# A change to a kernel

A Trainium2 kernel in raw Bass. Each change is traced through the code before it is run; then its result is given, and at the end why.

## The inputs

From the reference program:

~~~python
D_MODEL = 1024
BATCH = 1
SEQ = 512
DEPTH = 1
CHUNK = 64
D_MIX = D_MODEL
D_CONV = D_MIX // 2
CONV_WIDTH = 31
D_GLA_V = D_MIX - D_CONV
GLA_HEADS = 4
GLA_DV = D_GLA_V // GLA_HEADS
GLA_DK = GLA_DV // 2
D_GLA_K = GLA_HEADS * GLA_DK
GATE_RANK = 16
GATE_TAU = 16.0
SPLIT_SIZES = (D_CONV, D_CONV, D_GLA_K, D_GLA_K, D_GLA_V, D_GLA_V, GATE_RANK)
IN_COLS = sum(SPLIT_SIZES)
N_EXPERTS = 16
N_GROUPS = 4
EXPERTS_PER_GROUP = N_EXPERTS // N_GROUPS
TOP_K = 2
D_EXPERT = 704
EPS = 1e-6
kernel_name = 'hybrid_conv_gla_groupmoe_adaln_block'
_drawn_inputs = setup_inputs
def setup_inputs(seed: int = 0) -> dict:
    key = jax.random.key(seed)
    ks = jax.random.split(key, 24)
    f32 = jnp.float32
    nrm = lambda k, shape, s: jax.random.normal(k, shape, f32) * s
    return {
        'x': nrm(ks[0], (BATCH, SEQ, D_MODEL), 1.0),
        'c': nrm(ks[1], (BATCH, D_MODEL), 1.0),
        'w_ada': nrm(ks[2], (DEPTH, D_MODEL, 6 * D_MODEL), 0.3 * D_MODEL ** -0.5),
        'b_ada': nrm(ks[3], (DEPTH, 6 * D_MODEL), 0.05),
        'g_pre_mix': 1.0 + nrm(ks[4], (DEPTH, D_MODEL), 0.05),
        'g_post_mix': 1.0 + nrm(ks[5], (DEPTH, D_MODEL), 0.05),
        'g_pre_ffn': 1.0 + nrm(ks[6], (DEPTH, D_MODEL), 0.05),
        'g_post_ffn': 1.0 + nrm(ks[7], (DEPTH, D_MODEL), 0.05),
        'w_in': nrm(ks[8], (DEPTH, D_MODEL, IN_COLS), D_MODEL ** -0.5),
        'w_dw': nrm(ks[9], (DEPTH, CONV_WIDTH, D_CONV), CONV_WIDTH ** -0.5),
        'b_dw': nrm(ks[10], (DEPTH, D_CONV), 0.02),
        'conv_ln_g': 1.0 + nrm(ks[11], (DEPTH, D_CONV), 0.05),
        'conv_ln_b': nrm(ks[12], (DEPTH, D_CONV), 0.02),
        'w_gate_up': nrm(ks[13], (DEPTH, GATE_RANK, D_GLA_K), GATE_RANK ** -0.5),
        'b_gate': nrm(ks[14], (DEPTH, D_GLA_K), 0.1),
        'gla_norm_g': 1.0 + nrm(ks[15], (DEPTH, GLA_DV), 0.05),
        'w_out': nrm(ks[16], (DEPTH, D_MIX, D_MODEL), D_MIX ** -0.5),
        'w_router': nrm(ks[17], (D_MODEL, N_EXPERTS), D_MODEL ** -0.5),
        'b_router': nrm(ks[18], (N_EXPERTS,), 0.01),
        'w1': nrm(ks[19], (DEPTH, N_EXPERTS, D_MODEL, D_EXPERT), D_MODEL ** -0.5),
        'w3': nrm(ks[20], (DEPTH, N_EXPERTS, D_MODEL, D_EXPERT), D_MODEL ** -0.5),
        'w2': nrm(ks[21], (DEPTH, N_EXPERTS, D_EXPERT, D_MODEL), D_EXPERT ** -0.5),
    }
def setup_inputs(seed=0):
    import zlib
    import numpy as np
    out = dict(_drawn_inputs(seed))
    spreads = {}
    factors = {'g_post_ffn': 6.358,
     'b_dw': 5.876,
     'conv_ln_g': 3.377,
     'conv_ln_b': 4.726,
     'b_gate': 3.09,
     'gla_norm_g': 3.901}
    for name, (base, spread) in spreads.items():
        noise = np.random.default_rng([zlib.crc32(name.encode()), seed]).standard_normal(out[name].shape)
        drawn = base * np.exp(spread * noise) if base else spread * noise
        out[name] = __import__('jax').numpy.asarray(drawn.astype(out[name].dtype))
    for name, factor in factors.items():
        out[name] = (out[name] * factor).astype(out[name].dtype)
    return out
~~~

## The kernel

This version passes the check below. Parts that the changes do not touch are left out, as marked.

~~~python
import concourse.bass as bass
from concourse import mybir
P = 128
BANK = 512
T, D = 512, 1024
NT, KD = T // P, D // P
CONV, WIDTH = 512, 31
SHARED = 18
NC = CONV // P
HEADS, DK, DV, CHUNK = 4, 64, 128, 64
QK = HEADS * DK
NCH = T // CHUNK
RANK, TAU = 16, 16.0
SUMS = 4
UNIT = 256
EXPERTS, GROUPS, F = 16, 4, 704
FULL, LAST = F // P, F % P
F2 = F // 2
BLOCK = 128
ROUNDS = T // BLOCK
EPS = 1e-6
BIG = 1e30
def build(nc, x, c, w_ada, b_ada, g_pre_mix, g_post_mix, g_pre_ffn, g_post_ffn, w_in, w_dw, b_dw,
# ... lines 24 to 27 left out
    ALU, ACT, AX = mybir.AluOpType, mybir.ActivationFunctionType, mybir.AxisListType
    base = (nc.sbuf_base + 31) // 32 * 32
    def at(name, shape, dt, offset):
        return nc.alloc_sbuf_tensor_at(name, list(shape), dt, offset=base + 4 * offset).ap()
    PIECE = 2 * F
    RAW, SPLIT = 0, KD * PIECE + 6 * D
    KEEP = 2 * SPLIT
    raw13 = at("raw13", [P, KD, PIECE], f32, RAW)
# ... lines 36 to 51 left out
    hi13 = at("hi13", [P, 4, PIECE], f32r, SPLIT)
    lo13 = at("lo13", [P, 4, PIECE], f32r, SPLIT + 4 * PIECE)
# ... lines 54 to 63 left out
    ident = at("ident", [P, P], f32, o)
    ones = at("ones", [P, P], f32, o + 128)
    later = at("later", [P, P], f32, o + 256)
    w_r = at("w_r", [P, KD, EXPERTS], f32, o + 256)
    before = at("before", [P, P], bf16, o + 384)
    ones_b = at("ones_b", [P, P], bf16, o + 448)
    o += 512
    SMALLS = 344
# ... lines 72 to 108 left out
    h2T = at("h2T", [P, NT + 1, KD, P], f32, o)
    y_tmp = at("y_tmp", [P, D], f32, o + 2048)
    xe = at("xe", [P, D], f32, o)
    xeT = at("xeT", [P, KD, P], f32, o + 1024)
    x_hi = at("x_hi", [P, KD, P], f32r, o + 2048)
    x_lo = at("x_lo", [P, KD, P], f32r, o + 3072)
    o += 5120
# ... lines 116 to 122 left out
    he = at("he", [P, 6 * P], f32, o + 704)
# ... lines 124 to 134 left out
    psum = nc.alloc_psum_tensor("psum", [P, 8 * BANK], f32).ap()
    def bank(b, n=1):
        return psum[:, b * BANK:(b + n) * BANK]
    H1 = psum[:, 0:2 * BANK].rearrange("p (b n) -> p b n", b=2)[:, :, 0:F2]
    H3 = psum[:, 2 * BANK:4 * BANK].rearrange("p (b n) -> p b n", b=2)[:, :, 0:F2]
    TB, YB = 4, 6
    h2_rows = nc.dram_tensor("h2_rows", (T, D), f32).ap()
    token = nc.dram_tensor("token", (T * EXPERTS, 1), i32).ap()
    y_rows = nc.dram_tensor("y_rows", (T * EXPERTS, D), f32).ap()
# ... lines 144 to 153 left out
    def sem(name):
        return nc.alloc_semaphore(name)
# ... lines 156 to 171 left out
    tap_ok = [sem(f"tap_ok{j}") for j in range(NC)]
    TAPS = [WIDTH] * (NC - 1) + [WIDTH - SHARED]
# ... lines 174 to 176 left out
    y_mm, yss_ok, ystd_ok, x2_ok, x2ss_ok, x2std_ok, h2_ok = map(
        sem, ("y_mm", "yss_ok", "ystd_ok", "x2_ok", "x2ss_ok", "x2std_ok", "h2_ok"))
    h2T_up, h2T_a, h2T_v, logit_mm, exp_ok, exp_in, mask_ok, rank_mm, pos_ok = map(
        sem, ("h2T_up", "h2T_a", "h2T_v", "logit_mm", "exp_ok", "exp_in", "mask_ok", "rank_mm", "pos_ok"))
    ids_ok, picked, token_ok, scattered, rows_of_in, h2_out = map(sem, ("ids_ok", "picked", "token_ok", "scattered", "rows_of_in", "h2_out"))
# ... lines 182 to 185 left out
    raw2_in = [sem(f"raw2_in{i}") for i in range(3)]
    hi13_ok, lo13_ok, fed13, hi2_ok, lo2_ok, fed2 = map(
        sem, ("hi13_ok", "lo13_ok", "fed13", "hi2_ok", "lo2_ok", "fed2"))
    xe_in, xeT_up, xeT_ok, xhl_ok = map(sem, ("xe_in", "xeT_up", "xeT_ok", "xhl_ok"))
    silu_ok, he_ok, heT_up, hehi_ok, helo_ok = map(
        sem, ("silu_ok", "he_ok", "heT_up", "hehi_ok", "helo_ok"))
    ye_a, ye_v, ye_out = map(sem, ("ye_a", "ye_v", "ye_out"))
    back_in = [sem(f"back_in{i}") for i in range(NT)]
    f_okp, f_m1, f_mix, f_ss, f_std, f_r, f_ok, stored = map(sem, ("f_okp", "f_m1", "f_mix", "f_ss", "f_std", "f_r", "f_ok", "stored"))
    def reach(eng, s, value):
        if not isinstance(value, int) or value > 0:
            eng.wait_ge(s, value)
    def chain(eng, s):
        n = [0]
        def link(ins):
            ins.then_inc(s, 1)
            n[0] += 1
            eng.wait_ge(s, n[0])
        return link
    def most(eng):
        eng.wait_ge(pos_ok, 1)
        return eng.value_load(count[0:1, 0:1], min_val=0, max_val=T)
    V0 = 2 * CONV + 2 * QK
    G0 = V0 + HEADS * DV
    UNITS = ([("conv", j, (j * P, CONV + j * P)) for j in range(NC)]
             + [("kv", 0, (2 * CONV + QK,)), ("kv", 1, (V0,)), ("kv", 2, (V0 + UNIT,)), ("q", 0, (2 * CONV,)),
                ("g", 0, (G0,)), ("g", 1, (G0 + UNIT,))])
    NU = len(UNITS)
    LR0 = G0 + HEADS * DV
    PAIR = {("conv", 0): 0, ("conv", 1): 1, ("conv", 2): 2, ("conv", 3): 0, "lr": 1, ("kv", 0): 2, ("kv", 1): 0,
            ("kv", 2): 1, "z": 2, ("q", 0): 0, ("g", 0): 1, "later": 2, ("g", 1): 0}
    O_BANK = [4, 5, 0, 1]
    TILE = [0, 1, 3, 4]
    TERMS = {4: range(1, 4), 5: range(4, 7), 6: range(7, 11), 7: range(11, 15), 8: range(15, SHARED)}
    GLA_FIRST = [*range(NC, KD), *range(NC)]
    R = {}
# ... lines 222 to 227 left out
        R[name] = part
# ... lines 229 to 233 left out
    with block:
        @block.sync
        def _(sp):
# ... lines 237 to 240 left out
            def ada(b):
                if b >= 2:
                    sp.wait_ge(ada_summed, b - 1)
                sp.dma_start(ada_w[:, b % 2], w_ada_v[:, :, b * BANK:(b + 1) * BANK]).then_inc(ada_in[b % 2], 16)
            def unit(u):
                starts = UNITS[u][2]
                n = UNIT // len(starts)
                if u >= 2:
                    sp.wait_ge(wi_lo_ok, u - 1)
                for m, c0 in enumerate(starts):
                    sp.dma_start(w_i[:, u % 2, :, m * n:(m + 1) * n], w_in_v[:, :, c0:c0 + n]).then_inc(
                        wi_in[u % 2], 32 // len(starts))
# ... lines 253 to 267 left out
                unit(u)
            sp.wait_ge(ada_summed, 12)
            sp.dma_start(w_o, w_out[0].rearrange("(k p) n -> p k n", p=P)).then_inc(w_out_in, 16)
            def up(i, e):
                for g in range(4):
                    reach(sp, lo13_ok, KD * (i - 1) + 2 * (g + 1))
                    at_ = raw13[:, 2 * g:2 * g + 2]
                    sp.dma_start(at_[:, :, 0:F], w1_v[e, :, 2 * g:2 * g + 2, :]).then_inc(raw13_in[g], 16)
                    sp.dma_start(at_[:, :, F:], w3_v[e, :, 2 * g:2 * g + 2, :]).then_inc(raw13_in[g], 16)
            def down(i, e):
                for g in range(3):
                    reach(sp, lo2_ok, 6 * (i - 1) + 2 * (g + 1))
                    if g < 2:
                        sp.dma_start(raw2[:, 2 * g:2 * g + 2], w2_v[e, :, 2 * g:2 * g + 2, :]).then_inc(raw2_in[g], 32)
                    else:
                        sp.dma_start(raw2[:, 4], w2_v[e, :, 4, :]).then_inc(raw2_in[g], 16)
                        sp.dma_start(raw2[0:LAST, 5], w2[0, e, FULL * P:, :]).then_inc(raw2_in[g], 16)
# ... lines 285 to 296 left out
            def one_pass(i0):
                down(i0, 0)
                up(i0 + 1, 1)
                with sp.Fori(2, EXPERTS) as e:
                    up(i0 + e, e)
                    down(i0 + e - 1, e - 1)
                down(i0 + EXPERTS - 1, EXPERTS - 1)
            one_pass(0)
            over = most(sp)
            with sp.If(over > threshold):
# ... lines 307 to 310 left out
            for t in range(NT):
                sp.wait_ge(*((f_okp, t + 1) if t < 2 else (f_ok, t - 1)))
                sp.dma_start(out_v[:, t], result[:, t]).then_inc(stored, 16)
            sp.wait_ge(stored, 16 * NT)
        @block.gpsimd
        def _(gp):
            gp.iota(small["key"], pattern=[[-1, EXPERTS]], base=EXPERTS, channel_multiplier=0,
                    allow_small_or_imprecise_dtypes=True).then_inc(consts, 1)
            gp.iota(small["gkey"], pattern=[[-1, GROUPS]], base=GROUPS, channel_multiplier=0,
                    allow_small_or_imprecise_dtypes=True).then_inc(consts, 1)
# ... lines 321 to 347 left out
            def low(u):
                gp.wait_ge(wi_hi_ok, u + 1)
                gp.tensor_tensor(wi_lo[:, u % 2], w_i[:, u % 2], wi_hi[:, u % 2].bitcast(f32), ALU.subtract).then_inc(wi_lo_ok, 1)
                gp.wait_ge(wi_lo_ok, u + 1)
            def bias(r):
                gp.wait_ge(ada_summed, 5 + r)
                gp.wait_ge(bias_in, 32)
                row, s = slice(32 * (r % 4), 32 * (r % 4) + 1), r % SUMS
                gp.tensor_tensor(ada_sum[row, s], ada_sum[row, s], ada_bias[row, r // 4], ALU.add).then_inc(biased, 1)
                gp.wait_ge(biased, r + 1)
# ... lines 358 to 362 left out
            def added(tap):
                gp.wait_ge(*((first_tap, 1) if tap == 1 else (term_added, tap - 1)))
                gp.wait_ge(term_ok, tap)
                gp.tensor_tensor(conv[:, NC - 1], conv[:, NC - 1], term[:, tap % 2], ALU.add).then_inc(term_added, 1)
# ... lines 367 to 389 left out
            for n, k in enumerate(GLA_FIRST):
                gp.wait_ge(wo_hi_ok, n + 1)
                gp.tensor_tensor(wo_lo[:, k], w_o[:, k], wo_hi[:, k].bitcast(f32), ALU.subtract).then_inc(wo_lo_ok, 1)
                gp.wait_ge(wo_lo_ok, n + 1)
            gp.wait_ge(pos_ok, 1)
            gp.wait_ge(token_ok, 16)
            for t in range(NT):
                for k in range(2):
# ... lines 398 to 404 left out
            def load(i):
                reach(gp, xeT_up, i)
                column = rows_of[:, i:i + 1] if isinstance(i, int) else rows_of[:, bass.ds(i, 1)]
                gp.tensor_tensor(rows_now, column, no_row, ALU.add).then_inc(picked, 1)
                gp.wait_ge(picked, 2 * i + 1)
                gp.tensor_tensor(no_row, no_row, no_row, ALU.add).then_inc(picked, 1)
                gp.indirect_dma_start(out=xe, out_offset=None, in_=h2_rows,
                                      in_offset=bass.IndirectOffsetOnAxis(ap=rows_now, axis=0)).then_inc(xe_in, 16)
            def split_x(i):
                gp.wait_ge(xeT_ok, i + 1)
                reach(gp, fed13, KD * i)
                gp.tensor_tensor(x_hi, xeT, ones.unsqueeze(1).broadcast_to((P, KD, P)), ALU.mult).then_inc(xhl_ok, 1)
                gp.wait_ge(xhl_ok, 2 * i + 1)
                gp.tensor_tensor(x_lo, xeT, x_hi.bitcast(f32), ALU.subtract).then_inc(xhl_ok, 1)
            def store(i, r, e):
                gp.wait_ge(ye_a, i + 1)
                gp.wait_ge(ye_v, i + 1)
                gp.dma_start(y_rows_v[r, e], y_e).then_inc(ye_out, 16)
            def one_pass(i0, r):
                load(i0)
                split_x(i0)
                load(i0 + 1)
                split_x(i0 + 1)
                with gp.Fori(1, EXPERTS - 1) as e:
                    i = gp.snap(i0 + e)
                    load(i + 1)
                    split_x(i + 1)
                    store(i - 1, r, e - 1)
                for e in (EXPERTS - 2, EXPERTS - 1):
                    store(i0 + e, r, e)
            def gather(rounds):
                rows = y_rows[0:rounds * EXPERTS * BLOCK]
                for t in range(NT):
                    for k in range(2):
                        gp.indirect_dma_start(
                            out=back[:, t, k], out_offset=None, in_=rows,
                            in_offset=bass.IndirectOffsetOnAxis(ap=pos[:, 4 * k + t:4 * k + t + 1], axis=0)).then_inc(back_in[t], 16)
# ... lines 442 to 457 left out
        def _(act):
# ... lines 459 to 483 left out
            def high(u):
                act.wait_ge(wi_in[u % 2], 32 * (u // 2 + 1))
                if u >= 2:
                    act.wait_ge(unit_mm, u - 1)
                nc.scalar.activation(wi_hi[:, u % 2], w_i[:, u % 2], ACT.Copy).then_inc(wi_hi_ok, 1)
# ... lines 489 to 496 left out
            def term_of(tap):
                reach(act, term_added, tap - 2)
                nc.scalar.activation(term[:, tap % 2], uT[:, NC - 1, tap:tap + T], ACT.Copy,
                                     scale=dwT[:, NC - 1, tap:tap + 1]).then_inc(term_ok, 1)
# ... lines 501 to 559 left out
            def h2T_out(t):
                act.wait_ge(h2T_up, t + 1)
                nc.scalar.activation(h2T[:, TILE[t], 0:4].rearrange("p k n -> p (k n)"), bank(2 * t), ACT.Copy).then_inc(h2T_a, 1)
            for t in range(NT):
# ... lines 564 to 568 left out
                if t == NT - 1:
                    h2T_out(0)
                    h2T_out(1)
                act.wait_ge(x2_ok, 2 * t + 2)
                nc.scalar.activation(junk, x2[:, t], ACT.Square, accum_out=small["x2ss"][:, t:t + 1]).then_inc(x2ss_ok, 1)
                act.wait_ge(x2ss_ok, t + 1)
                nc.scalar.activation(small["x2std"][:, t:t + 1], small["x2ss"][:, t:t + 1], ACT.Sqrt, scale=1.0 / D,
                                     bias=small["eps"]).then_inc(x2std_ok, 1)
            h2T_out(NT - 2)
            h2T_out(NT - 1)
            act.wait_ge(exp_in, 1)
            nc.scalar.activation(R["p"], R["sh"], ACT.Exp).then_inc(exp_ok, 1)
            def split13(i, p):
                g = p // 2
                if p % 2 == 0:
                    act.wait_ge(raw13_in[g], 32 * (i + 1))
                reach(act, fed13, KD * i + p - 3)
                nc.scalar.activation(hi13[:, p % 4], raw13[:, p], ACT.Copy).then_inc(hi13_ok, 1)
            def split2(i, p):
                g = p // 2
                if p % 2 == 0:
                    act.wait_ge(raw2_in[g], 32 * (i + 1))
                reach(act, fed2, 6 * i + p - 2)
                n = P if p < FULL else LAST
                nc.scalar.activation(hi2[0:n, p % 3], raw2[0:n, p], ACT.Copy).then_inc(hi2_ok, 1)
            def silu(i):
                act.wait_ge(fed13, KD * (i + 1))
                reach(act, he_ok, i)
                nc.scalar.activation(s_act.rearrange("p (b n) -> p b n", b=2), H1, ACT.Silu).then_inc(silu_ok, 1)
            def x_out(i):
                act.wait_ge(xeT_up, i + 1)
                reach(act, xhl_ok, 2 * i)
                nc.scalar.activation(xeT.rearrange("p k n -> p (k n)"), bank(TB, 2), ACT.Copy).then_inc(xeT_ok, 1)
            def he_high(i):
                act.wait_ge(heT_up, i + 1)
                reach(act, fed2, 6 * i)
                nc.scalar.activation(he_hi.rearrange("p k n -> p (k n)"), bank(TB, 2)[:, 0:6 * P], ACT.Copy).then_inc(hehi_ok, 1)
            def y_out(i):
                act.wait_ge(fed2, 6 * (i + 1))
                reach(act, ye_out, 16 * i)
                nc.scalar.activation(y_e[:, 0:BANK], bank(YB), ACT.Copy).then_inc(ye_a, 1)
            def one_pass(i0):
                for p in range(4):
                    split13(i0, p)
                x_out(i0)
                for p in range(4, KD):
                    split13(i0, p)
                silu(i0)
                x_out(i0 + 1)
                for p in range(4):
                    split13(i0 + 1, p)
                he_high(i0)
                def body(i):
                    for p in range(4, KD):
                        split13(i, p)
                    for p in range(3):
                        split2(i - 1, p)
                    silu(i)
                    x_out(i + 1)
                    for p in range(3, 6):
                        split2(i - 1, p)
                    for p in range(4):
                        split13(i + 1, p)
                    y_out(i - 1)
                    he_high(i)
                body(i0 + 1)
                with act.Fori(2, EXPERTS - 1) as e:
                    body(act.snap(i0 + e))
                i = i0 + EXPERTS - 1
                for p in range(4, KD):
                    split13(i, p)
                for p in range(3):
                    split2(i - 1, p)
                silu(i)
                for p in range(3, 6):
                    split2(i - 1, p)
                for p in range(3):
                    split2(i, p)
                y_out(i - 1)
                he_high(i)
                for p in range(3, 6):
                    split2(i, p)
                y_out(i)
            act.wait_ge(y_mm, NT)
            act.wait_ge(x2_ok, 2 * NT)
            one_pass(0)
            over = most(act)
            with act.If(over > threshold):
                with act.Fori(1, ROUNDS) as r:
                    one_pass(act.snap(r * EXPERTS))
            def root(t):
                act.wait_ge(f_mix, t + 1)
                nc.scalar.activation(result[:, t], mixed[:, t], ACT.Square, accum_out=small["fss"][:, t:t + 1]).then_inc(f_ss, 1)
                act.wait_ge(f_ss, t + 1)
                nc.scalar.activation(small["fstd"][:, t:t + 1], small["fss"][:, t:t + 1], ACT.Sqrt, scale=1.0 / D,
                                     bias=small["eps"]).then_inc(f_std, 1)
            for t in range(NT):
                act.wait_ge(back_in[t], 32)
                nc.scalar.activation(mixed[:, t], back[:, t, 0], ACT.Copy, scale=small["wts"][:, t:t + 1]).then_inc(f_m1, 1)
                if t >= 1:
                    root(t - 1)
            root(NT - 1)
        @block.vector
        def _(dve):
# ... lines 673 to 679 left out
            def ada(b):
                dve.wait_ge(ada_in[b % 2], 16 * (b // 2 + 1))
                reach(dve, ada_mm, b - 3)
                s = ada_sum[:, b % SUMS]
                link(v.tensor_scalar(s, ada_w[:, b % 2, 0], small["csil"][:, 0:1], None, ALU.mult))
                for k in range(1, KD):
                    ins = v.scalar_tensor_tensor(out=s, in0=ada_w[:, b % 2, k], scalar=small["csil"][:, k:k + 1],
                                                 in1=s, op0=ALU.mult, op1=ALU.add)
                    if k < KD - 1:
                        link(ins)
                ins.then_inc(ada_summed, 1)
            def ada_row(r):
                dve.wait_ge(ada_mm, 5 + r)
                what, h = r // 2, slice(r % 2 * BANK, (r % 2 + 1) * BANK)
                b = bank(6 + r % 2)
                if r == 0:
                    dve.wait_ge(rows_in, 96)
                if what == 0:
                    v.tensor_tensor(gate1[:, h], b, gate1[:, h], ALU.mult).then_inc(ada_taken, 1)
                elif what == 1:
                    v.tensor_copy(shift2[:, h], b).then_inc(ada_taken, 1)
                elif what == 2:
                    v.scalar_tensor_tensor(out=scale2[:, h], in0=b, scalar=1.0, in1=scale2[:, h], op0=ALU.add,
                                           op1=ALU.mult).then_inc(ada_taken, 1)
                else:
                    v.tensor_tensor(gate2[:, h], b, gate2[:, h], ALU.mult).then_inc(ada_taken, 1)
# ... lines 706 to 715 left out
            def h_low(k):
                dve.wait_ge(hT_a, k + 1)
                v.tensor_tensor(hT_lo[:, k], h_tmp[:, k % 2], hT_hi[:, k].bitcast(f32), ALU.subtract).then_inc(hT_v, 1)
            for k in range(KD):
                dve.wait_ge(xT_up, k + 1)
# ... lines 721 to 727 left out
            def gated(j):
                dve.wait_ge(sig_ok, j + 1)
                v.tensor_tensor(uT[:, j, WIDTH - 1:], bank(2 * PAIR["conv", j]), sig[:, j % 2], ALU.mult).then_inc(u_ok, 1)
            def taps(chunks, first, unroll):
                def step(j, tap):
                    v.scalar_tensor_tensor(out=conv[:, j], in0=uT[:, j, bass.ds(tap, T)], scalar=dwT[:, j, bass.ds(tap, 1)],
                                           in1=conv[:, j], op0=ALU.mult, op1=ALU.add).then_inc(tap_ok[j], 1)
                for j in chunks:
                    if first == 0:
                        dve.wait_ge(u_ok, j + 1)
                        v.tensor_scalar(conv[:, j], uT[:, j, 0:T], dwT[:, j, 0:1], small["par"][:, 64 + j:65 + j], ALU.mult,
                                        ALU.add).then_inc(tap_ok[j], 1)
                    else:
                        step(j, first)
                assert (WIDTH - 1 - first) % unroll == 0
                with dve.Fori(0, (WIDTH - 1 - first) // unroll) as turn:
                    n = dve.snap(turn * unroll + 1)
                    for m in range(unroll):
                        for j in chunks:
                            dve.wait_ge(tap_ok[j], n + m)
                            step(j, n + (first + m))
            ada(4)
            ada(5)
# ... lines 751 to 763 left out
            gated(3)
            ada(11)
            ada_row(5)
            taps((0, 1), 0, 3)
            ada_row(6)
            ada_row(7)
            taps((2,), 0, 5)
            dve.wait_ge(decay_ok, 1)
            n_state = 0
            for n in range(NCH):
# ... lines 774 to 786 left out
            def y_low(n):
                k = GLA_FIRST[n]
                dve.wait_ge(yhi_ok, n + 1)
                src, hi, lo = (conv, conv_hi, conv_lo) if k < NC else (gT, g_hi, g_lo)
                v.tensor_tensor(lo[:, k % NC], src[:, k % NC], hi[:, k % NC].bitcast(f32), ALU.subtract).then_inc(ylo_ok, 1)
            dve.wait_ge(term_added, SHARED - 1)
            taps((NC - 1,), SHARED, 4)
            dve.wait_ge(unit_ok, 7)
            dve.wait_ge(ostd_ok, 1)
            link(v.reciprocal(small["or"], small["ostd"]))
            def diagonal(h):
                v.tensor_tensor(o_std[:, h % 2].rearrange("p (t n) -> p t n", t=NT), ident.unsqueeze(1).broadcast_to((P, NT, P)),
                                small["or"][:, NT * h:NT * (h + 1)].unsqueeze(2).broadcast_to((P, NT, P)), ALU.mult).then_inc(diag_ok, 1)
            diagonal(0)
            diagonal(1)
# ... lines 802 to 821 left out
            def h2T_out(t):
                dve.wait_ge(h2T_up, t + 1)
                v.tensor_copy(h2T[:, TILE[t], 4:KD].rearrange("p k n -> p (k n)"), bank(2 * t + 1)).then_inc(h2T_v, 1)
# ... lines 825 to 847 left out
            v.tensor_tensor(R["sh"], lg, wide(R["a"]), ALU.subtract).then_inc(exp_in, 1)
# ... lines 849 to 901 left out
            v.tensor_copy(count, R["a"][:, 0:1]).then_inc(pos_ok, 1)
            def split13(i, p):
                dve.wait_ge(hi13_ok, KD * i + p + 1)
                v.tensor_tensor(lo13[:, p % 4], raw13[:, p], hi13[:, p % 4].bitcast(f32), ALU.subtract).then_inc(lo13_ok, 1)
            def split2(i, p):
                dve.wait_ge(hi2_ok, 6 * i + p + 1)
                n = P if p < FULL else LAST
                v.tensor_tensor(lo2[0:n, p % 3], raw2[0:n, p], hi2[0:n, p % 3].bitcast(f32), ALU.subtract).then_inc(lo2_ok, 1)
            def gate(i):
                dve.wait_ge(silu_ok, i + 1)
                reach(dve, heT_up, i)
                v.tensor_tensor(he[:, 0:F].rearrange("p (b n) -> p b n", b=2), s_act.rearrange("p (b n) -> p b n", b=2), H3,
                                ALU.mult).then_inc(he_ok, 1)
            def he_low(i):
                dve.wait_ge(hehi_ok, i + 1)
                v.tensor_tensor(he_lo.rearrange("p k n -> p (k n)"), bank(TB, 2)[:, 0:6 * P],
                                he_hi.rearrange("p k n -> p (k n)").bitcast(f32), ALU.subtract).then_inc(helo_ok, 1)
            def y_out(i):
                dve.wait_ge(fed2, 6 * (i + 1))
                reach(dve, ye_out, 16 * i)
                v.tensor_copy(y_e[:, BANK:], bank(YB + 1)).then_inc(ye_v, 1)
            def one_pass(i0):
                for p in range(KD):
                    split13(i0, p)
                gate(i0)
                for p in range(4):
                    split13(i0 + 1, p)
                he_low(i0)
                def body(i):
                    for p in range(4, KD):
                        split13(i, p)
                    for p in range(3):
                        split2(i - 1, p)
                    gate(i)
                    for p in range(3, 6):
                        split2(i - 1, p)
                    for p in range(4):
                        split13(i + 1, p)
                    y_out(i - 1)
                    he_low(i)
                body(i0 + 1)
                with dve.Fori(2, EXPERTS - 1) as e:
                    body(dve.snap(i0 + e))
                i = i0 + EXPERTS - 1
                for p in range(4, KD):
                    split13(i, p)
                for p in range(3):
                    split2(i - 1, p)
                gate(i)
                for p in range(3, 6):
                    split2(i - 1, p)
                for p in range(3):
                    split2(i, p)
                y_out(i - 1)
                he_low(i)
                for p in range(3, 6):
                    split2(i, p)
                y_out(i)
            link(v.memset(he[:, F:], 0.0))
            one_pass(0)
            over = most(dve)
            with dve.If(over > threshold):
                with dve.Fori(1, ROUNDS) as r:
                    one_pass(dve.snap(r * EXPERTS))
            def mix(t):
                dve.wait_ge(f_m1, t + 1)
                v.scalar_tensor_tensor(out=mixed[:, t], in0=back[:, t, 1], scalar=small["wts"][:, NT + t:NT + t + 1],
                                       in1=mixed[:, t], op0=ALU.mult, op1=ALU.add).then_inc(f_mix, 1)
# ... lines 970 to 982 left out
        def _(pe):
# ... lines 984 to 991 left out
            def x_up(k):
                for t in range(NT):
                    if k == 0:
                        pe.wait_ge(xhat_ok, t + 1)
                    last = nc.tensor.transpose(bank(k)[:, t * P:(t + 1) * P], xhat[:, t, k * P:(k + 1) * P], ident)
                last.then_inc(xT_up, 1)
# ... lines 998 to 1008 left out
            def ada_row(r):
                pe.wait_ge(biased, r + 1)
                reach(pe, ada_taken, r - 1)
                mm(bank(6 + r % 2), ones, ada_sum[:, r % SUMS], start=True, stop=True).then_inc(ada_mm, 1)
# ... lines 1013 to 1105 left out
            def conv_mean(j):
                pe.wait_ge(tap_ok[j], TAPS[j])
                mm(bank(2), ones, conv[:, j], start=j == 0, stop=j == NC - 1).then_inc(mean_mm, 1)
# ... lines 1109 to 1136 left out
            def turn_h2(t):
                pe.wait_ge(h2_ok, t + 1)
                for k in range(KD):
                    last = nc.tensor.transpose(bank(2 * t, 2)[:, k * P:(k + 1) * P], h2[:, t, k * P:(k + 1) * P], ident)
                last.then_inc(h2T_up, 1)
            def logits(t):
                pe.wait_ge(h2T_a, t + 1)
                pe.wait_ge(h2T_v, t + 1)
                for k in range(KD):
                    last = mm(bank(2 * t)[:, 0:EXPERTS], h2T[:, TILE[t], k], w_r[:, k], start=k == 0, stop=k == KD - 1)
                last.then_inc(logit_mm, 1)
# ... lines 1148 to 1164 left out
            def turn_x(i):
                pe.wait_ge(xe_in, 16 * (i + 1))
                reach(pe, helo_ok, i - 1)
                for k in range(KD):
                    last = nc.tensor.transpose(bank(TB, 2)[:, k * P:(k + 1) * P], xe[:, k * P:(k + 1) * P], ident)
                last.then_inc(xeT_up, 1)
            def first(i):
                pe.wait_ge(xhl_ok, 2 * i + 2)
                reach(pe, he_ok, i)
                for p in range(KD):
                    pe.wait_ge(lo13_ok, KD * i + p + 1)
                    for n, (s, w) in enumerate(((x_hi, hi13), (x_hi, lo13), (x_lo, hi13))):
                        for b in range(4):
                            last = mm(bank(b)[:, 0:F2], s[:, p], w[:, p % 4, b * F2:(b + 1) * F2],
                                      start=p == 0 and n == 0, stop=p == KD - 1 and n == 2)
                    last.then_inc(fed13, 1)
            def second(i):
                reach(pe, helo_ok, i + 1)
                reach(pe, ye_a, i)
                reach(pe, ye_v, i)
                for p in range(6):
                    pe.wait_ge(lo2_ok, 6 * i + p + 1)
                    n_ = P if p < FULL else LAST
                    for n, (s, w) in enumerate(((he_hi, hi2), (he_hi, lo2), (he_lo, hi2))):
                        for b in range(2):
                            last = mm(bank(YB + b), s[0:n_, p], w[0:n_, p % 3, b * BANK:(b + 1) * BANK],
                                      start=p == 0 and n == 0, stop=p == 5 and n == 2)
                    last.then_inc(fed2, 1)
            def turn_he(i):
                pe.wait_ge(he_ok, i + 1)
                pe.wait_ge(xeT_ok, i + 2) if not last_of_pass[0] else pe.wait_ge(xeT_ok, i + 1)
                for k in range(6):
                    last = nc.tensor.transpose(bank(TB, 2)[:, k * P:(k + 1) * P], he[:, k * P:(k + 1) * P], ident)
                last.then_inc(heT_up, 1)
            last_of_pass = [False]
            def one_pass(i0):
                last_of_pass[0] = False
                turn_x(i0)
                first(i0)
                turn_x(i0 + 1)
                turn_he(i0)
                with pe.Fori(1, EXPERTS - 1) as e:
                    i = pe.snap(i0 + e)
                    first(i)
                    turn_x(i + 1)
                    second(i - 1)
                    turn_he(i)
                i = i0 + EXPERTS - 1
                first(i)
                second(i - 1)
                last_of_pass[0] = True
                turn_he(i)
                second(i)
            one_pass(0)
            over = most(pe)
# ... lines 1220 to 1222 left out
def kernel(**inputs):
# ... lines 1224 to 1228 left out
    for name in ("x", "c", "w_ada", "b_ada", "g_pre_mix", "g_post_mix", "g_pre_ffn", "g_post_ffn", "w_in", "w_dw",
# ... lines 1230 to 1233 left out
        args[name] = nc.dram_tensor(f"in_{name}", a.shape, mybir.dt.from_np(a.dtype), kind="ExternalInput").ap()
    out = nc.dram_tensor("out", (1, T, D), mybir.dt.float32, kind="ExternalOutput").ap()
# ... lines 1236 to 1239 left out
~~~

## The check

Each version is built for the chip and then run in the instruction-level simulator with its race detector on. The run must end, and the outputs must be finite and agree with the reference within bounds. A version can fail by a data race, a semaphore race, a deadlock, NaN or inf, wrong values, a read of memory that it has not written, or a refusal by the build. The simulator fills memory that was never written with NaN and refuses most reads of bytes that still belong to an earlier tile.

## Change 1, to the kernel above

~~~diff
--- before.py
+++ after.py
@@ -109,7 +109,6 @@
     h2T = at("h2T", [P, NT + 1, KD, P], f32, o)
     y_tmp = at("y_tmp", [P, D], f32, o + 2048)
     xe = at("xe", [P, D], f32, o)
-    xeT = at("xeT", [P, KD, P], f32, o + 1024)
     x_hi = at("x_hi", [P, KD, P], f32r, o + 2048)
     x_lo = at("x_lo", [P, KD, P], f32r, o + 3072)
     o += 5120
@@ -186,7 +185,7 @@
     raw2_in = [sem(f"raw2_in{i}") for i in range(3)]
     hi13_ok, lo13_ok, fed13, hi2_ok, lo2_ok, fed2 = map(
         sem, ("hi13_ok", "lo13_ok", "fed13", "hi2_ok", "lo2_ok", "fed2"))
-    xe_in, xeT_up, xeT_ok, xhl_ok = map(sem, ("xe_in", "xeT_up", "xeT_ok", "xhl_ok"))
+    xe_in, xeT_up, xhi_ok, xlo_ok = map(sem, ("xe_in", "xeT_up", "xhi_ok", "xlo_ok"))
     silu_ok, he_ok, heT_up, hehi_ok, helo_ok = map(
         sem, ("silu_ok", "he_ok", "heT_up", "hehi_ok", "helo_ok"))
     ye_a, ye_v, ye_out = map(sem, ("ye_a", "ye_v", "ye_out"))
@@ -268,8 +267,8 @@
                 unit(u)
             sp.wait_ge(ada_summed, 12)
             sp.dma_start(w_o, w_out[0].rearrange("(k p) n -> p k n", p=P)).then_inc(w_out_in, 16)
-            def up(i, e):
-                for g in range(4):
+            def up(i, e, groups=range(4)):
+                for g in groups:
                     reach(sp, lo13_ok, KD * (i - 1) + 2 * (g + 1))
                     at_ = raw13[:, 2 * g:2 * g + 2]
                     sp.dma_start(at_[:, :, 0:F], w1_v[e, :, 2 * g:2 * g + 2, :]).then_inc(raw13_in[g], 16)
@@ -297,10 +296,14 @@
             def one_pass(i0):
                 down(i0, 0)
                 up(i0 + 1, 1)
-                with sp.Fori(2, EXPERTS) as e:
+                with sp.Fori(2, EXPERTS - 1) as e:
                     up(i0 + e, e)
                     down(i0 + e - 1, e - 1)
-                down(i0 + EXPERTS - 1, EXPERTS - 1)
+                e = EXPERTS - 1
+                up(i0 + e, e, range(2))
+                down(i0 + e - 1, e - 1)
+                up(i0 + e, e, range(2, 4))
+                down(i0 + e, e)
             one_pass(0)
             over = most(sp)
             with sp.If(over > threshold):
@@ -391,6 +394,11 @@
                 gp.wait_ge(wo_hi_ok, n + 1)
                 gp.tensor_tensor(wo_lo[:, k], w_o[:, k], wo_hi[:, k].bitcast(f32), ALU.subtract).then_inc(wo_lo_ok, 1)
                 gp.wait_ge(wo_lo_ok, n + 1)
+            gp.wait_ge(y_mm, NT)
+            for p in range(4):
+                gp.wait_ge(hi13_ok, p + 1)
+                gp.tensor_tensor(lo13[:, p], raw13[:, p], hi13[:, p].bitcast(f32), ALU.subtract).then_inc(lo13_ok, 1)
+            gp.wait_ge(lo13_ok, 4)
             gp.wait_ge(pos_ok, 1)
             gp.wait_ge(token_ok, 16)
             for t in range(NT):
@@ -405,30 +413,22 @@
             def load(i):
                 reach(gp, xeT_up, i)
                 column = rows_of[:, i:i + 1] if isinstance(i, int) else rows_of[:, bass.ds(i, 1)]
+                reach(gp, picked, 2 * i)
                 gp.tensor_tensor(rows_now, column, no_row, ALU.add).then_inc(picked, 1)
                 gp.wait_ge(picked, 2 * i + 1)
                 gp.tensor_tensor(no_row, no_row, no_row, ALU.add).then_inc(picked, 1)
                 gp.indirect_dma_start(out=xe, out_offset=None, in_=h2_rows,
                                       in_offset=bass.IndirectOffsetOnAxis(ap=rows_now, axis=0)).then_inc(xe_in, 16)
-            def split_x(i):
-                gp.wait_ge(xeT_ok, i + 1)
-                reach(gp, fed13, KD * i)
-                gp.tensor_tensor(x_hi, xeT, ones.unsqueeze(1).broadcast_to((P, KD, P)), ALU.mult).then_inc(xhl_ok, 1)
-                gp.wait_ge(xhl_ok, 2 * i + 1)
-                gp.tensor_tensor(x_lo, xeT, x_hi.bitcast(f32), ALU.subtract).then_inc(xhl_ok, 1)
             def store(i, r, e):
                 gp.wait_ge(ye_a, i + 1)
                 gp.wait_ge(ye_v, i + 1)
                 gp.dma_start(y_rows_v[r, e], y_e).then_inc(ye_out, 16)
             def one_pass(i0, r):
                 load(i0)
-                split_x(i0)
                 load(i0 + 1)
-                split_x(i0 + 1)
                 with gp.Fori(1, EXPERTS - 1) as e:
                     i = gp.snap(i0 + e)
                     load(i + 1)
-                    split_x(i + 1)
                     store(i - 1, r, e - 1)
                 for e in (EXPERTS - 2, EXPERTS - 1):
                     store(i0 + e, r, e)
@@ -576,14 +576,17 @@
                                      bias=small["eps"]).then_inc(x2std_ok, 1)
             h2T_out(NT - 2)
             h2T_out(NT - 1)
-            act.wait_ge(exp_in, 1)
-            nc.scalar.activation(R["p"], R["sh"], ACT.Exp).then_inc(exp_ok, 1)
             def split13(i, p):
                 g = p // 2
                 if p % 2 == 0:
                     act.wait_ge(raw13_in[g], 32 * (i + 1))
                 reach(act, fed13, KD * i + p - 3)
                 nc.scalar.activation(hi13[:, p % 4], raw13[:, p], ACT.Copy).then_inc(hi13_ok, 1)
+            act.wait_ge(y_mm, NT)
+            for p in range(4):
+                split13(0, p)
+            act.wait_ge(exp_in, 1)
+            nc.scalar.activation(R["p"], R["sh"], ACT.Exp).then_inc(exp_ok, 1)
             def split2(i, p):
                 g = p // 2
                 if p % 2 == 0:
@@ -595,10 +598,10 @@
                 act.wait_ge(fed13, KD * (i + 1))
                 reach(act, he_ok, i)
                 nc.scalar.activation(s_act.rearrange("p (b n) -> p b n", b=2), H1, ACT.Silu).then_inc(silu_ok, 1)
-            def x_out(i):
+            def x_high(i):
                 act.wait_ge(xeT_up, i + 1)
-                reach(act, xhl_ok, 2 * i)
-                nc.scalar.activation(xeT.rearrange("p k n -> p (k n)"), bank(TB, 2), ACT.Copy).then_inc(xeT_ok, 1)
+                reach(act, fed13, KD * i)
+                nc.scalar.activation(x_hi.rearrange("p k n -> p (k n)"), bank(TB, 2), ACT.Copy).then_inc(xhi_ok, 1)
             def he_high(i):
                 act.wait_ge(heT_up, i + 1)
                 reach(act, fed2, 6 * i)
@@ -607,14 +610,14 @@
                 act.wait_ge(fed2, 6 * (i + 1))
                 reach(act, ye_out, 16 * i)
                 nc.scalar.activation(y_e[:, 0:BANK], bank(YB), ACT.Copy).then_inc(ye_a, 1)
-            def one_pass(i0):
-                for p in range(4):
+            def one_pass(i0, begun):
+                for p in range(begun, 4):
                     split13(i0, p)
-                x_out(i0)
+                x_high(i0)
                 for p in range(4, KD):
                     split13(i0, p)
                 silu(i0)
-                x_out(i0 + 1)
+                x_high(i0 + 1)
                 for p in range(4):
                     split13(i0 + 1, p)
                 he_high(i0)
@@ -624,7 +627,7 @@
                     for p in range(3):
                         split2(i - 1, p)
                     silu(i)
-                    x_out(i + 1)
+                    x_high(i + 1)
                     for p in range(3, 6):
                         split2(i - 1, p)
                     for p in range(4):
@@ -635,27 +638,23 @@
                 with act.Fori(2, EXPERTS - 1) as e:
                     body(act.snap(i0 + e))
                 i = i0 + EXPERTS - 1
+                for p in range(6):
+                    split2(i - 1, p)
                 for p in range(4, KD):
                     split13(i, p)
-                for p in range(3):
-                    split2(i - 1, p)
-                silu(i)
-                for p in range(3, 6):
-                    split2(i - 1, p)
+                y_out(i - 1)
                 for p in range(3):
                     split2(i, p)
-                y_out(i - 1)
+                silu(i)
                 he_high(i)
                 for p in range(3, 6):
                     split2(i, p)
                 y_out(i)
-            act.wait_ge(y_mm, NT)
-            act.wait_ge(x2_ok, 2 * NT)
-            one_pass(0)
+            one_pass(0, 4)
             over = most(act)
             with act.If(over > threshold):
                 with act.Fori(1, ROUNDS) as r:
-                    one_pass(act.snap(r * EXPERTS))
+                    one_pass(act.snap(r * EXPERTS), 0)
             def root(t):
                 act.wait_ge(f_mix, t + 1)
                 nc.scalar.activation(result[:, t], mixed[:, t], ACT.Square, accum_out=small["fss"][:, t:t + 1]).then_inc(f_ss, 1)
@@ -728,23 +727,25 @@
             def gated(j):
                 dve.wait_ge(sig_ok, j + 1)
                 v.tensor_tensor(uT[:, j, WIDTH - 1:], bank(2 * PAIR["conv", j]), sig[:, j % 2], ALU.mult).then_inc(u_ok, 1)
-            def taps(chunks, first, unroll):
+            def taps(chunks, first, last, unroll):
                 def step(j, tap):
                     v.scalar_tensor_tensor(out=conv[:, j], in0=uT[:, j, bass.ds(tap, T)], scalar=dwT[:, j, bass.ds(tap, 1)],
                                            in1=conv[:, j], op0=ALU.mult, op1=ALU.add).then_inc(tap_ok[j], 1)
+                begun = first if chunks[0] < NC - 1 else 0
                 for j in chunks:
                     if first == 0:
                         dve.wait_ge(u_ok, j + 1)
                         v.tensor_scalar(conv[:, j], uT[:, j, 0:T], dwT[:, j, 0:1], small["par"][:, 64 + j:65 + j], ALU.mult,
                                         ALU.add).then_inc(tap_ok[j], 1)
                     else:
+                        reach(dve, tap_ok[j], begun)
                         step(j, first)
-                assert (WIDTH - 1 - first) % unroll == 0
-                with dve.Fori(0, (WIDTH - 1 - first) // unroll) as turn:
+                assert (last - 1 - first) % unroll == 0
+                with dve.Fori(0, (last - 1 - first) // unroll) as turn:
                     n = dve.snap(turn * unroll + 1)
                     for m in range(unroll):
                         for j in chunks:
-                            dve.wait_ge(tap_ok[j], n + m)
+                            dve.wait_ge(tap_ok[j], n + (begun + m))
                             step(j, n + (first + m))
             ada(4)
             ada(5)
@@ -764,10 +765,11 @@
             gated(3)
             ada(11)
             ada_row(5)
-            taps((0, 1), 0, 3)
+            taps((0, 1), 0, 13, 4)
             ada_row(6)
             ada_row(7)
-            taps((2,), 0, 5)
+            taps((0, 1), 13, WIDTH, 1)
+            taps((2,), 0, WIDTH, 5)
             dve.wait_ge(decay_ok, 1)
             n_state = 0
             for n in range(NCH):
@@ -790,7 +792,7 @@
                 src, hi, lo = (conv, conv_hi, conv_lo) if k < NC else (gT, g_hi, g_lo)
                 v.tensor_tensor(lo[:, k % NC], src[:, k % NC], hi[:, k % NC].bitcast(f32), ALU.subtract).then_inc(ylo_ok, 1)
             dve.wait_ge(term_added, SHARED - 1)
-            taps((NC - 1,), SHARED, 4)
+            taps((NC - 1,), SHARED, WIDTH, 4)
             dve.wait_ge(unit_ok, 7)
             dve.wait_ge(ostd_ok, 1)
             link(v.reciprocal(small["or"], small["ostd"]))
@@ -912,6 +914,10 @@
                 reach(dve, heT_up, i)
                 v.tensor_tensor(he[:, 0:F].rearrange("p (b n) -> p b n", b=2), s_act.rearrange("p (b n) -> p b n", b=2), H3,
                                 ALU.mult).then_inc(he_ok, 1)
+            def x_low(i):
+                dve.wait_ge(xhi_ok, i + 1)
+                v.tensor_tensor(x_lo.rearrange("p k n -> p (k n)"), bank(TB, 2), x_hi.rearrange("p k n -> p (k n)").bitcast(f32),
+                                ALU.subtract).then_inc(xlo_ok, 1)
             def he_low(i):
                 dve.wait_ge(hehi_ok, i + 1)
                 v.tensor_tensor(he_lo.rearrange("p k n -> p (k n)"), bank(TB, 2)[:, 0:6 * P],
@@ -920,10 +926,15 @@
                 dve.wait_ge(fed2, 6 * (i + 1))
                 reach(dve, ye_out, 16 * i)
                 v.tensor_copy(y_e[:, BANK:], bank(YB + 1)).then_inc(ye_v, 1)
-            def one_pass(i0):
-                for p in range(KD):
+            def one_pass(i0, begun):
+                for p in range(begun, 4):
+                    split13(i0, p)
+                x_low(i0)
+                reach(dve, lo13_ok, begun)
+                for p in range(4, KD):
                     split13(i0, p)
                 gate(i0)
+                x_low(i0 + 1)
                 for p in range(4):
                     split13(i0 + 1, p)
                 he_low(i0)
@@ -933,6 +944,7 @@
                     for p in range(3):
                         split2(i - 1, p)
                     gate(i)
+                    x_low(i + 1)
                     for p in range(3, 6):
                         split2(i - 1, p)
                     for p in range(4):
@@ -943,26 +955,24 @@
                 with dve.Fori(2, EXPERTS - 1) as e:
                     body(dve.snap(i0 + e))
                 i = i0 + EXPERTS - 1
+                for p in range(6):
+                    split2(i - 1, p)
                 for p in range(4, KD):
                     split13(i, p)
-                for p in range(3):
-                    split2(i - 1, p)
-                gate(i)
-                for p in range(3, 6):
-                    split2(i - 1, p)
+                y_out(i - 1)
                 for p in range(3):
                     split2(i, p)
-                y_out(i - 1)
+                gate(i)
                 he_low(i)
                 for p in range(3, 6):
                     split2(i, p)
                 y_out(i)
             link(v.memset(he[:, F:], 0.0))
-            one_pass(0)
+            one_pass(0, 4)
             over = most(dve)
             with dve.If(over > threshold):
                 with dve.Fori(1, ROUNDS) as r:
-                    one_pass(dve.snap(r * EXPERTS))
+                    one_pass(dve.snap(r * EXPERTS), 0)
             def mix(t):
                 dve.wait_ge(f_m1, t + 1)
                 v.scalar_tensor_tensor(out=mixed[:, t], in0=back[:, t, 1], scalar=small["wts"][:, NT + t:NT + t + 1],
@@ -1169,7 +1179,7 @@
                     last = nc.tensor.transpose(bank(TB, 2)[:, k * P:(k + 1) * P], xe[:, k * P:(k + 1) * P], ident)
                 last.then_inc(xeT_up, 1)
             def first(i):
-                pe.wait_ge(xhl_ok, 2 * i + 2)
+                pe.wait_ge(xlo_ok, i + 1)
                 reach(pe, he_ok, i)
                 for p in range(KD):
                     pe.wait_ge(lo13_ok, KD * i + p + 1)
@@ -1190,15 +1200,13 @@
                             last = mm(bank(YB + b), s[0:n_, p], w[0:n_, p % 3, b * BANK:(b + 1) * BANK],
                                       start=p == 0 and n == 0, stop=p == 5 and n == 2)
                     last.then_inc(fed2, 1)
-            def turn_he(i):
+            def turn_he(i, last=False):
                 pe.wait_ge(he_ok, i + 1)
-                pe.wait_ge(xeT_ok, i + 2) if not last_of_pass[0] else pe.wait_ge(xeT_ok, i + 1)
+                pe.wait_ge(xlo_ok, i + 1 if last else i + 2)
                 for k in range(6):
-                    last = nc.tensor.transpose(bank(TB, 2)[:, k * P:(k + 1) * P], he[:, k * P:(k + 1) * P], ident)
-                last.then_inc(heT_up, 1)
-            last_of_pass = [False]
+                    turned = nc.tensor.transpose(bank(TB, 2)[:, k * P:(k + 1) * P], he[:, k * P:(k + 1) * P], ident)
+                turned.then_inc(heT_up, 1)
             def one_pass(i0):
-                last_of_pass[0] = False
                 turn_x(i0)
                 first(i0)
                 turn_x(i0 + 1)
@@ -1210,10 +1218,9 @@
                     second(i - 1)
                     turn_he(i)
                 i = i0 + EXPERTS - 1
+                second(i - 1)
                 first(i)
-                second(i - 1)
-                last_of_pass[0] = True
-                turn_he(i)
+                turn_he(i, last=True)
                 second(i)
             one_pass(0)
             over = most(pe)
~~~

### Trace

1. The hunks, in order:
   - `xeT` goes; `xe`, `x_hi` and `x_lo` keep their offsets.
   - `xeT_ok`/`xhl_ok` become `xhi_ok`/`xlo_ok`.
   - SP: `up` takes `groups`; the last expert loads groups 0-1, then `down(14)`, groups 2-3, `down(15)`.
   - Pool: makes `lo13` pieces 0-3 of expert 0, `load` gains a `picked` wait, `split_x` goes.
   - ACT: `split13(0, 0..3)` moves ahead of Exp, `x_high` replaces `x_out`, the tail is reordered.
   - DVE: `taps` gains `last`, `ada_row(6)` and `(7)` move earlier, `x_low` is new, the tail is reordered.
   - PE: `first` and `turn_he` wait on `xlo_ok`; `second(14)` precedes `first(15)`.

2. Taps, by count. `taps((0, 1), 0, 13, 4)`: 12 % 4 = 0, three turns. Tap 0 brings `tap_ok` to 1; turn 0 waits 1..4 and does taps 1..4; turn 2 does 9..12. The count is 13. `taps((0, 1), 13, WIDTH, 1)` has `begun` 13: it waits for 13, does tap 13 (count 14), then 17 turns wait `n + 13` = 14..30 and do taps 14..30. The end is 31, what `TAPS` asks. Chunk 2: 30 % 5 = 0. Chunk 3: `begun` is 0, one step and 12 more make 13 = 31 - 18, also as `TAPS` has it.

3. Can the earlier `ada_row(6)` block? DVE waits for `ada_mm` 11; PE needs `biased` 7, and that needs `ada_summed` 11, which `ada(10)` gives, issued on DVE before this wait. Row 6 needs `ada_taken` 5 and row 7 needs 6, both from preceding rows. PE's and Pool's places for these rows are left out, so a PE wait on `tap_ok` placed before them cannot be excluded. The printed lines show no cycle.

4. ACT's early split. The removed lines waited `y_mm` NT and `x2_ok` 2*NT. The first is restated before the split. The second is met in the norm loop: `act.wait_ge(x2_ok, 2 * t + 2)` at t = 3 asks 8 = 2*NT. So `hi13` retains both waits. Does raw data arrive without Exp? It rests on `raw13_in`; the lines holding expert 0's `up` are left out.

5. Pool's `lo13`. It waits for `y_mm` NT and `hi13_ok` p+1; the latter carries ACT's `x2_ok` wait too. `y_mm` needs `wo_lo`, issued earlier on the same queue, so Pool does not wait on its own later work. The operands are SBUF, legal for Pool. Which earlier buffers lie under `lo13` is left out; unlike before, this write may run during DVE's routing.

6. Two engines now increment `lo13_ok`. Can a wait be met by the wrong one? Pool gives 1..4. DVE performs no increment for expert 0 before `reach(dve, lo13_ok, begun)`, so counts 5 up follow all four. Each Pool core takes its instructions in order and an instruction completes when all eight have finished, as the Trainium skill's GPSIMD page states, so count 2 means pieces 0 and 1. SP's `up(1)` for g = 0 waits for 2, g = 1 for 4: raw reads are finished, ACT's included through `hi13_ok`. Later passes use `begun` 0, with DVE alone.

7. Pool's `load`. `picked` gains two a trip. Load 1 waits 2, then 3; load 2 waits 4, then 5. The added wait orders the read of `no_row` after its previous write. `rows_now` and `xe` are reused only after `xeT_up` i, so both gather i-1 and PE's read of it have ended.

8. `x_hi`/`x_lo`. `x_high(i)` waits `xeT_up` i+1 and `fed13` 8*i, so all matmuls of expert i-1 have left both buffers. `x_low(i)` waits `xhi_ok` i+1 and inherits that. `first(i)` waits `xlo_ok` i+1, so both halves exist. At the first write the bytes overlap `y_tmp` and `h2T[:, 3]`; `xeT_up` stands behind PE's logits and, through `xe_in` and `pos_ok`, DVE's routing. DVE takes a single PSUM input; ACT reads PSUM and writes SBUF, both legal.

9. Banks 4-5. `turn_x(0)`, then `first(0)` needs `xlo_ok` 1, so `turn_x(1)` meets finished readers. `turn_he(0)` waits `xlo_ok` 2. `turn_x(2)` waits `helo_ok` 1, meaning `he_low(0)` is done. At i = 14 `turn_he` waits 16. At i = 15 `second(14)` has waited `helo_ok` 15 before `turn_he(15)`. A second pass starts behind `second(15)`, which waited 16. ACT and DVE readers are serialized by `xhi_ok` and `hehi_ok`.

10. First trips for deadlock. ACT: `x_high(0)`, pieces 4-7 at `fed13` 1..4, silu at 8, `x_high(1)`. PE gives them with `first(0)`, `turn_x(1)`. DVE: `x_low(0)`, pieces 4-7, gate, `x_low(1)`; `turn_he(0)` follows. In `body(1)`, `split2(0, 3)` wants `fed2` 1 after `x_high(2)`/`x_low(2)`; PE runs `turn_x(2)` then `second(0)`, compatible. Pool's load 3 follows store 0, which needs `fed2` 6 only.

11. Middle trip and tail. Trip 7: PE does `first(7)`, `turn_x(8)`, `second(6)`, `turn_he(7)`; the streams match. Tail: `split2(14, 3)` wants `fed2` 85, from `second(14)`, now first on PE, whose needs `helo_ok` 15 and `ye_a`/`ye_v` 14 come from `body(14)`. `split13(15, 4)` wants `fed13` 121 from `first(15)`. `y_out(14)` wants 90 and `ye_out` 224, from store 13. `split2(15, 2)` wants 90; silu and gate then let `turn_he(15)` run; `split2(15, 3)` wants 91 from `second(15)`.

12. SP in the tail. `up(15)` groups 0-1 wait `lo13_ok` 114 and 116, enough for the pieces 0-3 in `body(14)`. `down(14)` waits `lo2_ok` 80, 82, 84, from `split2(13)` in that body. Groups 2-3 wait 118 and 120, and `down(15)` 86..90 from `split2(14)`. Each precedes its consumer.

13. Weighing: no printed line yields a fault. The riskiest new access is Pool's early `lo13` write with its shared semaphore; `gp.wait_ge(y_mm, NT)`, the `hi13_ok` wait and `reach(dve, lo13_ok, begun)` close it as far as is printed. What remains are the overlaps in left-out lines and the order of PE's `ada_row` calls. A pass is forecast.

Verdict before the run: it passes the check (chance of passing: 80 in 100).

### Result

The version passed the check.

## Why change 1 passed

A near version failed with a data race:

~~~text
RaceCondition: Single-core race (core 0)
READ(smalls_81) without proper synchronization with prior op WRITE(smalls_81) which is Pool instruction #87, but this READ is only synchronized with Pool instructions through #86.
Prior Instruction I-780 :  PL TensorTensor wait:S[picked]>=1 out=[dt.int32@smalls_81_set+274:[[344, 128], [1, 1]]] in=[dt.int32@smalls_81_set+274:[[344, 128], [1, 1]], dt.int32@smalls_81_set+274:[[344, 128], [1, 1]]] op=AluOpType.add  update:S[picked]++1
[cut]
~~~

From that version to this one:

~~~diff
--- before.py
+++ after.py
@@ -414,4 +414,5 @@
                 reach(gp, xeT_up, i)
                 column = rows_of[:, i:i + 1] if isinstance(i, int) else rows_of[:, bass.ds(i, 1)]
+                reach(gp, picked, 2 * i)
                 gp.tensor_tensor(rows_now, column, no_row, ALU.add).then_inc(picked, 1)
                 gp.wait_ge(picked, 2 * i + 1)
~~~

The place most easily broken is Pool's `no_row`, rewritten by `gp.tensor_tensor(no_row, no_row, no_row, ALU.add)` and read by the next `load`.

Before the change, `split_x(i)` stood between. Its `gp.wait_ge(xhl_ok, 2 * i + 1)` waited on a Pool instruction issued after that write, over the same partitions, and so covered it. With `split_x` removed, `gp.wait_ge(picked, 2 * i + 1)` covers only the first add. `reach(gp, xeT_up, i)` runs through the gather, which itself waited only for that add.

In the near version the prior write, I-780, waits for `picked` 1, so it is the second add of load 0. The reader's own line is cut from the message; in the printed code the next read of `no_row` is the first add of load 1, and the message has the read covered through Pool #86 but not #87. The one line that differs, `reach(gp, picked, 2 * i)`, makes load 1 wait for 2, which includes #87; load 2 waits for 4.

The deciding rule comes from the message: Pool's issue order alone does not order a read after a Pool write. The Trainium skill's GPSIMD page names stale reads only across different cores. The write covers 128 partitions and load 1's first add takes the same `no_row`, so each core would read its own share. Whether the near version would misread on a chip is not run.

The trace in hindsight. The forecast was right. Step 7 decided it: "The added wait orders the read of `no_row` after its previous write", with load 1 waiting 2 and load 2 waiting 4, which recount correctly. It did not say that the removed `xhl_ok` wait had given this order before, and step 13 ranked the early `lo13` write as riskier.

Step 10's "needs `fed2` 6 only" is too narrow: store 0 waits for `ye_a` and `ye_v`, and ACT and DVE issue `split13(2, 0..3)` before `y_out(0)`. The counts 31 and 13 for the taps, 85, 90, 91 and 121 in the tail, and 114 to 120 on SP all recount.

Steps 3, 4 and 5 rested partly on left-out lines: PE's `ada_row` calls, expert 0's `up`, and what lies under `lo13`. Step 8's routing order and step 5's `wo_lo` dependency did too. The pass settles these doubts for the simulated run only.

To carry over. To check: when removing a block from a Pool loop, check whether its waits also ordered an earlier Pool write before the next trip's read of the same bytes; here deleting `split_x` left `no_row` needing a wait or an explicit drain, and the wait on its own `picked` count gives it.
